# A change to a kernel

A Trainium2 kernel in Tile for eight cores. Each change is traced through the code before it is run; then its result is given, and at the end why.

## The inputs

From the reference program:

~~~python
D_MODEL = 2048
BATCH = 1
SEQ = 512
DEPTH = 1
CHUNK = 64
N_META = 16
PAD_LEAD = CHUNK - N_META
EPS = 1e-6
SSD_HEADS = 32
SSD_HEAD_DIM = 64
D_SSD = SSD_HEADS * SSD_HEAD_DIM
SSD_GROUPS = 8
SSD_HEADS_PER_GROUP = SSD_HEADS // SSD_GROUPS
D_STATE = 128
CONV_WIDTH = 4
D_CONV = D_SSD + 2 * SSD_GROUPS * D_STATE
ATT_Q_HEADS = 16
ATT_KV_HEADS = 4
ATT_REP = ATT_Q_HEADS // ATT_KV_HEADS
ATT_HEAD_DIM = 64
D_ATT = ATT_Q_HEADS * ATT_HEAD_DIM
D_KV = ATT_KV_HEADS * ATT_HEAD_DIM
WINDOW = 128
WINDOW_CHUNKS = WINDOW // CHUNK
BAND = (WINDOW_CHUNKS + 1) * CHUNK
ROPE_THETA = 10000.0
D_MIX = D_SSD + D_ATT
D_IN_PROJ = D_SSD + D_CONV + SSD_HEADS + D_ATT + 2 * D_KV + D_ATT
kernel_name = "hymba_ssd_swa_sink_streaming_layer"
_drawn_inputs = setup_float32
def setup_float32(seed: int = 0) -> dict:
    key = jax.random.key(0)
    ks = jax.random.split(key, 14)
    f32 = jnp.float32
    x = jax.random.normal(ks[0], (BATCH, SEQ, D_MODEL), f32)
    meta_tokens = jax.random.normal(ks[1], (N_META, D_MODEL), f32)
    norm_pre_w = 1.0 + 0.01 * jax.random.normal(ks[2], (DEPTH, D_MODEL), f32)
    w_in = jax.random.normal(ks[3], (DEPTH, D_MODEL, D_IN_PROJ), f32) * D_MODEL ** -0.5
    conv_w = jax.random.normal(ks[4], (DEPTH, CONV_WIDTH, D_CONV), f32) * CONV_WIDTH ** -0.5
    conv_b = 0.02 * jax.random.normal(ks[5], (DEPTH, D_CONV), f32)
    dt0 = jnp.exp(jax.random.uniform(ks[6], (DEPTH, SSD_HEADS), f32,
                                     minval=math.log(1e-3), maxval=math.log(1e-1)))
    dt_bias = dt0 + jnp.log(-jnp.expm1(-dt0))
    a_log = jnp.log(jax.random.uniform(ks[7], (DEPTH, SSD_HEADS), f32, minval=1.0, maxval=16.0))
    d_skip = 1.0 + 0.01 * jax.random.normal(ks[8], (DEPTH, SSD_HEADS), f32)
    ssd_norm_w = 1.0 + 0.01 * jax.random.normal(ks[9], (DEPTH, D_SSD), f32)
    attn_sinks = 0.5 * jax.random.normal(ks[10], (DEPTH, ATT_Q_HEADS), f32)
    w_out = jax.random.normal(ks[11], (DEPTH, D_MIX, D_MODEL), f32) * D_MIX ** -0.5
    norm_post_w = 1.0 + 0.01 * jax.random.normal(ks[12], (DEPTH, D_MODEL), f32)
    return {"x": x, "meta_tokens": meta_tokens, "norm_pre_w": norm_pre_w, "w_in": w_in,
            "conv_w": conv_w, "conv_b": conv_b, "dt_bias": dt_bias, "a_log": a_log,
            "d_skip": d_skip, "ssd_norm_w": ssd_norm_w, "attn_sinks": attn_sinks,
            "w_out": w_out, "norm_post_w": norm_post_w}
def setup_float32(seed=0):
    import zlib
    import numpy as np
    out = dict(_drawn_inputs(seed))
    spreads = {}
    factors = {'norm_pre_w': 5.152,
     'd_skip': 64.0,
     'ssd_norm_w': 63.424,
     'attn_sinks': 8.0,
     'norm_post_w': 46.9,
     'conv_b': 8.0}
    for name, (base, spread) in spreads.items():
        noise = np.random.default_rng([zlib.crc32(name.encode()), seed]).standard_normal(out[name].shape)
        drawn = base * np.exp(spread * noise) if base else spread * noise
        out[name] = __import__('jax').numpy.asarray(drawn.astype(out[name].dtype))
    for name, factor in factors.items():
        out[name] = (out[name] * factor).astype(out[name].dtype)
    return out
def setup_inputs():
    return {k: jnp.asarray(v).astype(jnp.bfloat16) for k, v in setup_float32(0).items()}
~~~

## The kernel

This version passes the check below.

~~~python
import ml_dtypes
import numpy as np
import concourse.bass as bass
from concourse import mybir
F32 = mybir.dt.float32
BF = mybir.dt.bfloat16
F16 = mybir.dt.float16
ACTF = mybir.ActivationFunctionType
ALU = mybir.AluOpType
AX = mybir.AxisListType
EPS = 1e-6
PIECES = ((0, 2), (2, 2), (4, 4))
MASKED = -1e30
SEM_M = len(PIECES)
SEM_S, SEM_G = SEM_M + 4, SEM_M + 8
NF = 10
NK = 16
NT = 4
META = 16
SEQ = 512
TOK = SEQ + META
C_Z, C_XS, C_B, C_C, C_DT, C_Q, C_K, C_V, C_G = 0, 2048, 4096, 5120, 6144, 6176, 7200, 7456, 7712
def input_shard_spec():
    eight = ("core_a", "core_b", "hbm")
    return {
        "dt_bias": (None, eight),
        "a_log": (None, eight),
        "d_skip": (None, eight),
        "attn_sinks": (None, eight),
        "ssd_norm_w": (None, eight),
    }
def _constants():
    p = np.arange(128)
    ident = np.eye(128)
    triu = (p[:, None] <= p[None, :]).astype(np.float64)
    strict = (p[:, None] > p[None, :]).astype(np.float64)
    late = p >= 64
    aug = np.zeros((128, 5, 3, NF))
    aug[:, NT, 2, 0] = np.where(p >= META, MASKED, 0.0)
    aug[:, 0, 0:2, 0] = 1.0
    for t in range(NT):
        aug[:, t, 2, 1 + 2 * t] = np.where(late, MASKED, 0.0)
        aug[:, t, 2, 2 + 2 * t] = np.where(late, 0.0, MASKED)
        aug[:, t, 0:2, 1 + 2 * t] = ~late[:, None]
        if t > 0:
            aug[:, t, 0:2, 2 * t] = late[:, None]
    one = np.concatenate([triu, strict, aug.reshape(128, -1)], 1)
    half = 32
    inv = 10000.0 ** (-np.arange(half) / half)
    pos = np.zeros((128, 5))
    for t in range(NT):
        pos[:, t] = META + 128 * t + p
    pos[:, 4] = p
    ang = pos[:, :, None] * inv[None, None, :]
    cos, sin = np.cos(ang), np.sin(ang)
    rope = np.concatenate([cos, -sin, sin], 2)
    same = p[:, None] // 8 == p[None, :] // 8
    b = ml_dtypes.bfloat16
    return ident.astype(b), one.astype(b), rope.reshape(128, -1).astype(np.float32), same.astype(np.float32)
def kernel(tc, ins, outs):
    nc = tc.nc
    out = outs[0]
    consts = [nc.inline_tensor(a, name=f"k_const{i}") for i, a in enumerate(_constants())]
    with (
        tc.sbuf_pool(name="sb", bufs=1) as sb,
        tc.sbuf_pool(name="wk", bufs=2) as wk,
        tc.psum_pool(name="ps", bufs=1) as ps,
    ):
        _body(tc, nc, ins, out, consts, sb, wk, ps)
def _body(tc, nc, ins, out, consts, sb, wk, ps):
    d_ident, d_one, d_rope, d_same = consts
    V, S, G, T = nc.vector, nc.scalar, nc.gpsimd, nc.tensor
    act = S.activation
    S.preload_act_table_set("exp_and_others")
    x = ins["x"][0]
    w_in = ins["w_in"][0].rearrange("(k p) c -> p k c", p=128)
    w_out = ins["w_out"][0]
    load = nc.sync.dma_start
    ident = sb.tile([128, 128], BF, name="ident")
    S.dma_start(out=ident[:], in_=d_ident[:, :])
    same = sb.tile([128, 128], F32, name="same")
    S.dma_start(out=same[:], in_=d_same[:, :])
    nw_rows = sb.tile([16, 128], BF, name="nw_rows")
    S.dma_start(out=nw_rows[:], in_=ins["norm_pre_w"][0].rearrange("(k p) -> k p", p=128))
    nw_own = sb.tile([8, 128], BF, name="nw_own")
    xs = sb.tile([128, 2, 1024], BF, name="xs")
    xm = sb.tile([128, 256], BF, name="xm")
    wz = sb.tile([128, NK, 260], BF, name="wz")
    wx = sb.tile([128, NK, 512], BF, name="wx")
    wq = sb.tile([128, NK, 384], BF, name="wq")
    wo = sb.tile([128, 8, 3, 256], BF, name="wo")
    xres = sb.tile([128, NT, 256], BF, name="xres")
    one = sb.tile([128, 256 + 15 * NF], BF, name="one")
    rope = sb.tile([128, 5, 96], F32, name="rope")
    rows = sb.tile([5, 512], BF, name="rows")
    small = sb.tile([128, 16], BF, name="small")
    wssd = sb.tile([128, 256], BF, name="wssd")
    wpost = sb.tile([128, 256], BF, name="wpost")
    pid = nc.sync.partition_id()
    tile_id = pid // 2
    half = pid % 2
    load(out=xs[:, 0, :], in_=x[bass.ds(tile_id * 128, 128), bass.ds(half * 1024, 1024)])
    load(out=xs[:, 1, :], in_=x[bass.ds(tile_id * 128, 128), bass.ds((pid + 1) % 2 * 1024, 1024)])
    load(out=nw_own[:], in_=ins["norm_pre_w"][0].rearrange("(k p) -> k p", p=128)[bass.ds(half * 8, 8), :])
    load(out=xm[:], in_=ins["meta_tokens"].rearrange("t (b c) -> (t b) c", b=8))
    def load_w(dst, col, n, unit, who=None):
        who = pid if who is None else who
        load(out=dst, in_=w_in[:, unit, bass.ds(col + who * n, n)])
    ha, hb, al = slice(0, 8), slice(8, 16), slice(0, 16)
    load_w(wz[:, ha, 0:256], C_Z, 256, ha)
    load_w(wz[:, hb, 0:256], C_Z, 256, hb)
    load_w(wz[:, :, 256:260], C_DT, 4, al)
    load(out=small[:, 0:4], in_=ins["dt_bias"][:, :].partition_broadcast(128))
    load(out=small[:, 4:8], in_=ins["a_log"][:, :].partition_broadcast(128))
    load(out=small[:, 8:12], in_=ins["d_skip"][:, :].partition_broadcast(128))
    load(out=small[:, 12:14], in_=ins["attn_sinks"][:, :].partition_broadcast(128))
    for lo, n, col in ((0, 256, 256), (C_B - 2048, 128, 0), (C_C - 2048, 128, 128)):
        load(out=rows[0:4, col:col + n], in_=ins["conv_w"][0][:, bass.ds(lo + pid * n, n)])
        load(out=rows[4:5, col:col + n], in_=ins["conv_b"][:, bass.ds(lo + pid * n, n)])
    load(out=wssd[:], in_=ins["ssd_norm_w"][:, :].partition_broadcast(128))
    load_w(wx[:, ha, 256:512], C_XS, 256, ha)
    load_w(wx[:, hb, 256:512], C_XS, 256, hb)
    load_w(wx[:, :, 0:128], C_B, 128, al)
    load(out=one[:], in_=d_one[:, :])
    load_w(wx[:, :, 128:256], C_C, 128, al)
    load_w(wq[:, :, 128:192], C_K, 64, al, pid // 2)
    load_w(wq[:, :, 192:256], C_V, 64, al, pid // 2)
    load_w(wq[:, :, 0:128], C_Q, 128, al)
    load(out=rope[:], in_=d_rope[:, :].rearrange("p (t c) -> p t c", t=5))
    load_w(wq[:, :, 256:384], C_G, 128, al)
    own = bass.ds(pid * 256, 256)
    w_ssd = w_out[0:2048, :].rearrange("(r i p) c -> p r i c", r=8, i=2)
    w_att = w_out[2048:3072, :].rearrange("(r p) c -> p r c", r=8)
    for i in range(2):
        load(out=wo[:, :, i, :], in_=w_ssd[:, :, i, own])
    load(out=wo[:, :, 2, :], in_=w_att[:, :, own])
    load(out=xres[:], in_=x.rearrange("(t p) c -> p t c", t=NT)[:, :, own])
    load(out=wpost[:], in_=ins["norm_post_w"][:, own].partition_broadcast(128))
    triu = one[:, 0:128]
    mhalf = sb.tile([128, 8], F32, name="mhalf")
    G.memset(mhalf[:], -0.5)
    def rsqrt(dst, src, scale, eps=EPS):
        n, m = src.shape
        V.tensor_scalar(dst, src, scale, eps, ALU.mult, ALU.add)
        G.tensor_tensor(dst, dst, mhalf[0:n, 0:m], ALU.pow)
    epsb = sb.tile([128, 1], F32, name="epsb")
    G.memset(epsb[:], EPS)
    qk = sb.tile([128, 5, 3, 128], BF, name="qk")
    G.memset(qk[:], 0.0)
    qkT = [sb.tile([128, 3, 128], BF, name=f"qkT{t}") for t in range(NT + 1)]
    vt = sb.tile([128, 5, 64], BF, name="vt")
    G.memset(vt[:, 0, :], 0.0)
    dtr = sb.tile([128, 5, 4], F32, name="dtr")
    G.memset(dtr[:, 4, :], 0.0)
    u = [sb.tile([128, 3 + TOK], F32, name=f"u{c}") for c in range(4)]
    for c in range(4):
        G.memset(u[c][:, 0:3], 0.0)
    def bank(tag, shape, dt=F32):
        return ps.tile(shape, dt, name=tag, tag=tag, bufs={"tp": 3, "acc": 2, "s": 3}[tag])
    nw = sb.tile([128, 24], F32, name="nw")
    pw = sb.tile([128, 4, 5], F32, name="pw")
    mine = [sb.tile([128, n, 128], BF, name=f"mine{i}") for i, (_, n) in enumerate(PIECES)]
    hn = [sb.tile([128, 8, n, 128], BF, name=f"hn{i}") for i, (_, n) in enumerate(PIECES)]
    hm = sb.tile([128, NK, META], BF, name="hm")
    gm = [sb.tile([128, 8, 384], BF, name=f"gm{t}") for t in range(NT)]
    gss = [sb.tile([128, 8, 1], F32, name=f"gss{t}") for t in range(NT)]
    gat = [sb.tile([128, 8, 256], BF, name=f"gat{t}") for t in range(NT)]
    scrap = sb.tile([128, 512], BF, name="scrap")
    KO = [(i, (h, j), h * 8 + lo + j) for i, (lo, n) in enumerate(PIECES) for h in range(2) for j in range(n)]
    def toks(i, kk, t=None):
        h, j = kk
        if t is None:
            return hn[i][:].rearrange("p (t h) j c -> p t h j c", h=2)[:, :, h, j, :]
        return hn[i][:, 2 * t + h, j, :]
    def pre_norm(cc):
        p = bank("tp", [128, 24], BF)
        T.transpose(p[:, 0:16], nw_rows[:], ident[0:16, 0:16])
        T.transpose(p[:, 16:24], nw_own[:], ident[0:8, 0:8])
        V.tensor_copy(nw[:], p[:])
        ss = wk.tile([128, 6], F32, name="ss")
        for h in range(2):
            act(scrap[:, 0:512], xs[:, h, 0:512], ACTF.Square, accum_out=ss[:, h:h + 1])
            V.scalar_tensor_tensor(scrap2[:, 0:512], xs[:, h, 512:1024], 1.0, xs[:, h, 512:1024], ALU.mult, ALU.mult, accum_out=ss[:, 2 + h:3 + h])
        act(scrap[:, 0:256], xm[:], ACTF.Square, accum_out=ss[:, 4:5])
        q = bank("s", [128, 1])
        T.matmul(q[:], same[:], ss[:, 4:5], start=True, stop=True)
        V.tensor_reduce(ss[:, 5:6], ss[:, 0:4], AX.X, ALU.add)
        r = wk.tile([128, 2], F32, name="prs")
        rsqrt(r[:, 0:1], ss[:, 5:6], 1.0 / 2048)
        rsqrt(r[:, 1:2], q[:], 1.0 / 2048)
        xn = sb.tile([128, 1024], BF, name="xn")
        xmn = sb.tile([128, 256], BF, name="xmn")
        V.tensor_scalar(xn[:, 0:512], xs[:, 0, 0:512], r[:, 0:1], None, ALU.mult)
        act(xn[:, 512:1024], xs[:, 0, 512:1024], ACTF.Copy, scale=r[:, 0:1])
        V.tensor_scalar(xmn[:], xm[:], r[:, 1:2], None, ALU.mult)
        for i, (lo, n) in enumerate(PIECES):
            p = bank("tp", [128, n, 128], BF)
            for j in range(n):
                T.transpose(p[:, j, :], xn[:, 128 * (lo + j):128 * (lo + j) + 128], ident[:])
            V.tensor_tensor(mine[i][:], p[:], nw[:, 16 + lo:16 + lo + n].unsqueeze(2).broadcast_to([128, n, 128]), ALU.mult)
            cc.remote_dma_broadcast_einops(hn[i][:].rearrange("p r k t -> p r (k t)"), mine[i][:].rearrange("p k t -> p (k t)"), remote_sem=cc.sems[i], repeat="R p f -> S p R f")
        p = bank("tp", [128, 2, 128], BF)
        for j in range(2):
            T.transpose(p[:, j, :], xmn[:, 128 * j:128 * j + 128], ident[:])
        w = nw[:, 0:16].rearrange("p (b j) -> p j b", j=2)
        V.tensor_tensor(
            hm[:].rearrange("p (b j) t -> p j b t", j=2), p[:].rearrange("p j (t b) -> p j b t", b=8),
            w.unsqueeze(3).broadcast_to([128, 2, 8, META]), ALU.mult)
        for i in range(len(PIECES)):
            cc.wait_inc(cc.sems[i], 16, acquire=[hn[i][:]])
    scrap2 = sb.tile([128, 512], BF, name="scrap2")
    def setup_params():
        p = bank("tp", [128, 4, 6], BF)
        for c in range(4):
            T.transpose(p[:, c, 0:5], rows[:, 128 * c:128 * c + 128], ident[0:5, 0:5])
        V.tensor_scalar(pw[:], p[:, :, 0:5], 0.5, None, ALU.mult)
    qkb, gate = {}, {}
    mix = [sb.tile([128, 3, 128], BF, name=f"mix{t}") for t in range(NT)]
    def setup_masks():
        G.tensor_copy(tri16[:], one[:, 0:256])
        G.tensor_copy(qk[:, :, :, 64:64 + NF], one[:, 256:].rearrange("p (t e f) -> p t e f", t=5, e=3))
    def project_q(t):
        n = 128 if t < NT else META
        lo = 0 if t < NT else 128
        if t < NT:
            p = bank("acc", [128, 256])
            for e, (i, kk, k) in enumerate(KO):
                T.matmul(p[:], toks(i, kk, t), wq[:, k, 0:256], start=e == 0, stop=e == NK - 1)
                if e in (3, 7, 11):
                    yield
        else:
            w = bank("s", [128, META])
            for k in range(NK):
                T.matmul(w[:], wq[:, k, 128:256], hm[:, k, :], start=k == 0, stop=k == NK - 1)
            kvT = sb.tile([128, META], BF, name="kvT")
            S.copy(kvT[:], w[:])
            yield
            p = bank("tp", [128, 256], BF)
            T.transpose(p[0:n, 128:256], kvT[:], ident[:])
        slot = t + 1 if t < NT else 0
        h0 = 0 if t < NT else 2
        nh = 3 - h0
        s = wk.tile([128, 3, 64], F32, name="qs")
        S.copy(s[0:n, h0:3, :].rearrange("p a c -> p (a c)"), p[0:n, lo:192])
        S.mul(vt[0:n, slot, :], p[0:n, 192:256], 0.5)
        q3 = s[0:n].rearrange("p h (e d) -> p h e d", e=2)[:, h0:3]
        a = wk.tile([128, 3, 2, 32], F32, name="ra")
        b = wk.tile([128, 3, 2, 32], F32, name="rb")
        r = rope[0:n, t, :].rearrange("p (f d) -> p f d", f=3)
        G.tensor_tensor(a[0:n, h0:3], q3, r[:, 0, :].unsqueeze(1).unsqueeze(1).broadcast_to([n, nh, 2, 32]), ALU.mult)
        for e in range(2):
            G.tensor_tensor(b[0:n, h0:3, e, :], q3[:, :, 1 - e, :], r[:, 1 + e, :].unsqueeze(1).broadcast_to([n, nh, 32]), ALU.mult)
        fl = lambda w: w[0:n].rearrange("p h e d -> p h (e d)")[:, h0:3, :]
        G.tensor_tensor(qk[0:n, t, h0:3, 0:64], fl(a), fl(b), ALU.add)
        yield
    def project_g(t):
        p = bank("acc", [128, 128])
        for e, (i, kk, k) in enumerate(KO):
            T.matmul(p[:], toks(i, kk, t), wq[:, k, 256:384], start=e == 0, stop=e == NK - 1)
            if e == 7:
                yield
        th = wk.tile([128, 128], F32, name="gth")
        act(th[:], p[:], ACTF.Tanh, scale=0.5)
        gt = wk.tile([128, 128], F32, name="ggt", bufs=4)
        V.scalar_tensor_tensor(gt[:], th[:], 1.0, p[:], ALU.add, ALU.mult)
        gate[t] = gt
        yield
    def project_dt_meta():
        p = bank("s", [128, 4])
        for k in range(NK):
            T.matmul(p[0:META, :], hm[:, k, :], wz[:, k, 256:260], start=k == 0, stop=k == NK - 1)
        V.tensor_tensor(dtr[0:META, 4, :], p[0:META, :], small[0:META, 0:4], ALU.add)
    dt = sb.tile([128, 5, 4], F32, name="dt")
    dA = sb.tile([128, 5, 4], F32, name="dA")
    dAh = sb.tile([128, 5, 4], F16, name="dAh")
    tri16 = sb.tile([128, 256], F16, name="tri16")
    ones16 = sb.tile([128, 128], F16, name="ones16")
    ecd = sb.tile([128, 2, 5, 4], F32, name="ecd")
    negsink = sb.tile([128, 2], F32, name="negsink")
    sink = sb.tile([128, 2], F32, name="sink")
    dsk = sb.tile([128, 2, 128], BF, name="dsk")
    G.memset(ones16[:], 1.0)
    def dt_batch():
        tmp = [sb.tile([128, 5, 4], F32, name=f"dtt{i}") for i in range(4)]
        aneg = sb.tile([128, 4], F32, name="aneg")
        act(aneg[:], small[:, 4:8], ACTF.Exp)
        bc = lambda ap: ap.unsqueeze(1).broadcast_to([128, 5, 4])
        V.scalar_tensor_tensor(tmp[1][:], dtr[:], -1.0, dtr[:], ALU.mult, ALU.max)
        act(tmp[2][:], tmp[1][:], ACTF.Exp, scale=-1.0)
        act(tmp[3][:], tmp[2][:], ACTF.Ln, bias=1.0)
        V.scalar_tensor_tensor(dt[:], dtr[:], 0.0, tmp[3][:], ALU.max, ALU.add)
        V.scalar_tensor_tensor(dA[:], dt[:], -1.0, bc(aneg[:]), ALU.mult, ALU.mult)
        V.tensor_scalar(dA[:], dA[:], -60000.0, None, ALU.max)
        V.tensor_copy(dAh[:], dA[:])
        V.tensor_copy(sink[:], small[:, 12:14])
        V.tensor_scalar(negsink[:], small[:, 12:14], -1.0, None, ALU.mult)
        for a in range(2):
            V.tensor_tensor(
                dsk[:, a, :].rearrange("p (r c) -> p r c", r=2),
                ident[:].rearrange("p (r c) -> p r c", r=2),
                small[:, 8 + 2 * a:10 + 2 * a].unsqueeze(2).broadcast_to([128, 2, 64]),
                ALU.mult,
            )
    def cums():
        p = bank("s", [128, 2, 5, 4])
        fl = lambda a: a.rearrange("p t r -> p (t r)")
        for i, m in enumerate((tri16[:, 0:128], ones16[:])):
            T.matmul(p[:, i].rearrange("p t r -> p (t r)"), m, fl(dAh[:]), start=True, stop=True)
        act(ecd[:], p[:], ACTF.Exp)
    xb = [sb.tile([128, TOK], BF, name=f"xb{c}") for c in range(4)]
    def project_x(c):
        p, pm = bank("acc", [128, SEQ]), bank("s", [128, META])
        for e, (i, kk, k) in enumerate(KO):
            w = wx[:, k, 128 * c:128 * c + 128]
            T.matmul(p[:], w, toks(i, kk), start=e == 0, stop=e == NK - 1)
            T.matmul(pm[:], w, hm[:, k, :], start=e == 0, stop=e == NK - 1)
            if e % 4 == 3 and e < NK - 1:
                yield
        S.copy(u[c][:, 3:19], pm[:])
        S.copy(u[c][:, 19:3 + TOK], p[:])
        v = wk.tile([128, TOK], F32, name="cv")
        act(v[:], u[c][:, 0:TOK], ACTF.Identity, scale=pw[:, c, 0:1], bias=pw[:, c, 4:5])
        for i in range(1, 4):
            V.scalar_tensor_tensor(v[:], u[c][:, i:i + TOK], pw[:, c, i:i + 1], v[:], ALU.mult, ALU.add)
        e = wk.tile([128, TOK], F32, name="ce", bufs=1)
        act(e[:], v[:], ACTF.Tanh)
        V.scalar_tensor_tensor(xb[c][:], e[:], 1.0, v[:], ALU.add, ALU.mult)
        yield
    st = {}
    def att1(t):
        e0 = 0 if t < NT else 2
        p = bank("tp", [128, 3, 128], BF)
        for e in range(e0, 3):
            T.transpose(p[:, e, :], qk[:, t, e, :], ident[:])
        S.copy(qkT[t][:, e0:3, :], p[:, e0:3, :])
    def att2(t):
        p = bank("s", [128, 2, 256])
        for h in range(2):
            for i, u_ in enumerate((t - 1 if t else NT, t)):
                T.matmul(p[:, h, 128 * i:128 * i + 128], qkT[t][:, h, :], qkT[u_][:, 2, :], start=True, stop=True, skip_group_check=True)
        mx = wk.tile([128, 2], F32, name="mx")
        V.tensor_reduce(mx[:], p[:], AX.X, ALU.max)
        nm = wk.tile([128, 2], F32, name="nm")
        V.scalar_tensor_tensor(nm[:], mx[:], -0.125, negsink[:], ALU.mult, ALU.min)
        st["sc", t] = p, nm
    def att2e(t):
        p, nm = st["sc", t]
        es = wk.tile([128, 2], F32, name="es")
        V.tensor_tensor(es[:], sink[:], nm[:], ALU.add)
        pe = wk.tile([128, 2, 256], BF, name="pe")
        rs = wk.tile([128, 2], F32, name="rs")
        for h in range(2):
            act(pe[:, h, :], p[:, h, :], ACTF.Exp, scale=0.125, bias=nm[:, h:h + 1], accum_out=rs[:, h:h + 1])
        act(es[:], es[:], ACTF.Exp)
        st["att", t] = pe, rs, es
    def att2b(t):
        pe, rs, es = st["att", t]
        V.tensor_tensor(rs[:], rs[:], es[:], ALU.add)
        rd = wk.tile([128, 2], F32, name="rd", bufs=4)
        V.reciprocal(rd[:], rs[:])
        st["att", t] = pe, rd
    def att3(t):
        pe = st["att", t][0]
        p = bank("tp", [128, 4, 128], BF)
        for h in range(2):
            for i in range(2):
                T.transpose(p[:, 2 * h + i, :], pe[:, h, 128 * i:128 * i + 128], ident[:])
        pt = wk.tile([128, 4, 128], BF, name="pt")
        S.copy(pt[:], p[:])
        st["pt", t] = pt
    def att4(t):
        _, rd = st["att", t]
        pt = st["pt", t]
        p = bank("s", [128, 2, 64])
        for h in range(2):
            for i in range(2):
                T.matmul(p[:, h, :], pt[:, 2 * h + i, :], vt[:, t + i, :], start=i == 0, stop=i == 1)
        for h in range(2):
            V.scalar_tensor_tensor(mix[t][:, 2, 64 * h:64 * h + 64], p[:, h, :], rd[:, h:h + 1], gate[t][:, 64 * h:64 * h + 64], ALU.mult, ALU.mult)
    zg = sb.tile([128, NT, 256], F32, name="zg")
    zp = {}
    def project_z(t, pieces):
        if 0 in pieces:
            zp[t] = bank("acc" if t < 2 else "s", [128, 260])
        p = zp[t]
        for e, (i, kk, k) in enumerate(KO):
            if i in pieces:
                T.matmul(p[:], toks(i, kk, t), wz[:, k, :], start=e == 0, stop=e == NK - 1)
        if len(PIECES) - 1 not in pieces:
            return
        th = wk.tile([128, 256], F32, name="zth")
        act(th[:], p[:, 0:256], ACTF.Tanh, scale=0.5)
        V.tensor_tensor(dtr[:, t, :], p[:, 256:260], small[:, 0:4], ALU.add)
        V.scalar_tensor_tensor(zg[:, t, :], th[:], 1.0, p[:, 0:256], ALU.add, ALU.mult)
    E = [sb.tile([128, 4, 128], BF, name=f"E{t}") for t in range(NT)]
    hst = [sb.tile([128, 4, 64], F32, name=f"h{t}") for t in range(NT)]
    hsb = [sb.tile([128, 256], BF, name=f"hb{t}") for t in range(NT)]
    def seg(t):
        rh = wk.tile([128, 4, 128], F16, name="seg")
        for r in range(4):
            V.tensor_scalar(rh[:, r, :], triu, dA[:, t, r:r + 1], None, ALU.mult)
        p = bank("s", [128, 4, 128])
        T.matmul(p[:].rearrange("p r l -> p (r l)"), tri16[:, 128:256], rh[:].rearrange("p r l -> p (r l)"), start=True, stop=True)
        act(E[t][:], p[:], ACTF.Exp)
    bx = lambda ap, n=128: ap.unsqueeze(2).broadcast_to([n, 4, 64])
    def ssd_meta():
        n = META
        rh = wk.tile([128, 2, 4], BF, name="mrh")
        p = bank("s", [128, 4])
        T.matmul(p[0:n, :], tri16[0:n, 128:128 + n], dAh[0:n, 4, :], start=True, stop=True)
        de = wk.tile([128, 4], F32, name="mde")
        act(de[0:n, :], p[0:n, :], ACTF.Exp)
        V.tensor_tensor(de[0:n, :], de[0:n, :], dt[0:n, 4, :], ALU.mult)
        q = bank("tp", [128, 3, 128], BF)
        for i, c in enumerate((2, 3, 0)):
            T.transpose(q[0:n, i, :], xb[c][:, 0:n], ident[:])
        xd = wk.tile([128, 256], BF, name="mxd")
        V.tensor_tensor(xd[0:n, :].rearrange("p (r c) -> p r c", r=4), q[0:n, 0:2, :].rearrange("p a (r c) -> p (a r) c", r=2), bx(de[0:n, :], n), ALU.mult)
        bt = wk.tile([128, 128], BF, name="mbt")
        V.tensor_copy(bt[0:n, :], q[0:n, 2, :])
        st["meta"] = bt, xd
    def ssd_meta2():
        n = META
        bt, xd = st["meta"]
        p2 = bank("s", [128, 256])
        T.matmul(p2[:], bt[0:n, :], xd[0:n, :], start=True, stop=True)
        V.tensor_copy(hst[0][:].rearrange("p r c -> p (r c)"), p2[:])
        S.copy(hsb[0][:], p2[:])
    def ssd1(t):
        lo = META + 128 * t
        w = bank("tp", [128, 512])
        q = w[:, 0:192].bitcast(BF).rearrange("p (i c) -> p i c", i=3)
        p = w[:, 256:384]
        for i, c in enumerate((2, 3, 0) if t < NT - 1 else (2, 3)):
            T.transpose(q[:, i, :], xb[c][:, lo:lo + 128], ident[:])
        T.matmul(p, xb[0][:, lo:lo + 128], xb[1][:, lo:lo + 128], start=True, stop=True)
        xd = wk.tile([128, 256], BF, name="xd")
        V.tensor_tensor(xd[:].rearrange("p (r c) -> p r c", r=4), q[:, 0:2, :].rearrange("p a (r c) -> p (a r) c", r=2), bx(dt[:, t, :]), ALU.mult)
        bt = xe = None
        if t < NT - 1:
            bt = wk.tile([128, 128], BF, name="bt")
            V.tensor_copy(bt[:], q[:, 2, :])
            xe = wk.tile([128, 256], BF, name="xe")
            G.tensor_tensor(xe[:].rearrange("p (r c) -> p r c", r=4), xd[:].rearrange("p (r c) -> p r c", r=4), E[t][:, :, 127:128].broadcast_to([128, 4, 64]), ALU.mult)
        cb = wk.tile([128, 128], BF, name="cb")
        V.tensor_tensor(cb[:], p, triu, ALU.mult)
        M = wk.tile([128, 4, 128], BF, name="M")
        V.tensor_tensor(M[:], E[t][:], cb[:].unsqueeze(1).broadcast_to([128, 4, 128]), ALU.mult)
        st["ssd", t] = xd, bt, xe, M
    def ssd2a(t):
        _, bt, xe, _ = st["ssd", t]
        p2 = bank("s", [128, 256])
        T.matmul(p2[:], bt[:], xe[:], start=True, stop=True)
        for r in range(4):
            V.scalar_tensor_tensor(hst[t + 1][:, r, :], hst[t][:, r, :], ecd[:, 1, t, r:r + 1], p2[:, 64 * r:64 * r + 64], ALU.mult, ALU.add)
    def ssd2h(t):
        S.copy(hsb[t][:], hst[t][:].rearrange("p r c -> p (r c)"))
    def ssd2(t):
        lo = META + 128 * t
        xd, _, _, M = st["ssd", t]
        p = bank("s", [128, 2, 256])
        for a in range(2):
            T.matmul(p[:, 0, 128 * a:128 * a + 128], xb[2 + a][:, lo:lo + 128], dsk[:, a, :], start=True, stop=False, skip_group_check=True)
            for r in (2 * a, 2 * a + 1):
                T.matmul(p[:, 0, 64 * r:64 * r + 64], M[:, r, :], xd[:, 64 * r:64 * r + 64], start=False, stop=True, skip_group_check=True)
        T.matmul(p[:, 1, :], xb[1][:, lo:lo + 128], hsb[t][:], start=True, stop=True, skip_group_check=True)
        y = yt[t][:, 0:256]
        y4 = y.rearrange("p (r c) -> p r c", r=4)
        V.tensor_tensor(y4, p[:, 1, :].rearrange("p (r c) -> p r c", r=4), bx(ecd[:, 0, t, :]), ALU.mult)
        V.tensor_tensor(y, y, p[:, 0, :], ALU.add)
        V.tensor_tensor(y, y, zg[:, t, :], ALU.mult)
        s1 = wk.tile([128, 2], F32, name="s1", bufs=3)
        st["rms", t] = y, s1
    def rms1(t):
        y, s1 = st["rms", t]
        act(scrap[:, 0:257], yt[t][:], ACTF.Square, scale=1.0 / 16, accum_out=s1[:, 0:1])
        G.tensor_tensor(s1[:, 1:2], s1[:, 0:1], mhalf[:, 0:1], ALU.pow)
    def rms2(t):
        y, s1 = st["rms", t]
        V.scalar_tensor_tensor(mix[t][:, 0:2, :].rearrange("p a c -> p (a c)"), y, s1[:, 1:2], wssd[:], ALU.mult, ALU.mult)
    yt = [sb.tile([128, 257], F32, name=f"y{t}") for t in range(NT)]
    for t in range(NT):
        G.memset(yt[t][:, 256:257], 16 * (4 * EPS) ** 0.5)
    mixT = [sb.tile([128, 3, 128], BF, name=f"mixT{t}") for t in range(NT)]
    def ssd3(t, cc):
        mx = mix[t]
        q = bank("tp", [128, 3, 128], BF)
        for i in range(3):
            T.transpose(q[:, i, :], mx[:, i, :], ident[:])
        S.copy(mixT[t][:], q[:])
        cc.remote_dma_broadcast_einops(gm[t][:], mixT[t][:].rearrange("p i c -> p (i c)"), remote_sem=cc.sems[SEM_M + t], repeat="R p f -> S p R f")
        cc.wait_inc(cc.sems[SEM_M + t], 16, acquire=[gm[t][:]])
    fin = [sb.tile([128, 256], BF, name=f"fin{t}") for t in range(NT)]
    def out_proj(t, cc):
        p = bank("acc" if t < 2 else "s", [128, 256])
        for r in range(8):
            for i in range(3):
                T.matmul(p[:], gm[t][:, r, 128 * i:128 * i + 128], wo[:, r, i, :], start=r + i == 0, stop=r == 7 and i == 2)
            if r in (1, 3, 5):
                yield
        s2 = wk.tile([128, 1], F32, name="s2", bufs=4)
        act(scrap[:, 256:512], p[:], ACTF.Square, accum_out=s2[:, 0:1])
        cc.remote_dma_broadcast_einops(gss[t][:], s2[:, 0:1], remote_sem=cc.sems[SEM_S + t], repeat="R p f -> S p R f")
        cc.wait_inc(cc.sems[SEM_S + t], 16, acquire=[gss[t][:]])
        st["fin", t] = p
        yield
    def scale(t):
        p = st["fin", t]
        r = wk.tile([128, 3], F32, name="frs", bufs=4)
        o = wk.tile([128, 256], F32, name="o", bufs=4)
        if t != 2:
            V.tensor_tensor(o[:], p[:], wpost[:], ALU.mult)
        V.tensor_reduce(r[:, 0:1], gss[t][:].rearrange("p r f -> p (r f)"), AX.X, ALU.add)
        if t < 2:
            rsqrt(r[:, 2:3], r[:, 0:1], 1.0 / 2048)
        else:
            act(r[:, 1:2], r[:, 0:1], ACTF.Sqrt, scale=1.0 / 2048, bias=epsb[:])
        if t == 2:
            V.tensor_tensor(o[:], p[:], wpost[:], ALU.mult)
        if t > 1:
            V.reciprocal(r[:, 2:3], r[:, 1:2])
        st["sc3", t] = o, r
    def finish(t, cc):
        o, r = st["sc3", t]
        V.scalar_tensor_tensor(fin[t][:], o[:], r[:, 2:3], xres[:, t, :], ALU.mult, ALU.add)
        cc.remote_dma_broadcast_einops(gat[t][:], fin[t][:], remote_sem=cc.sems[SEM_G + t], repeat="R p f -> S p R f")
        cc.wait_inc(cc.sems[SEM_G + t], 16, acquire=[gat[t][:]])
        nc.sync.dma_start(out=out[0, 128 * t:128 * t + 128, :], in_=gat[t][:].rearrange("p r c -> p (r c)"))
    def warm(n):
        p = bank("s", [128, 512])
        for _ in range(n):
            T.matmul(p[:], ident[:], xs[:, 0, 0:512], start=True, stop=True)
    def weave(gen, pieces):
        for _ in gen:
            if pieces:
                for f in pieces.pop(0):
                    f()
    def P(f, *a):
        return lambda: f(*a)
    PE, POOL, DVE, ACT = (getattr(mybir.EngineType, e) for e in ("PE", "Pool", "DVE", "Activation"))
    with tc.collective(
        replica_groups=[list(range(8))],
        shared_outs=[h[:].rearrange("p r k t -> p r (k t)") for h in hn] + [g[:] for g in gm + gss + gat],
        sems=SEM_G + NT,
    ) as cc:
        with tc.manual_schedule(engines={PE}):
            pre_norm(cc)
            warm(5)
            for i in range(len(PIECES)):
                for t in range(NT):
                    project_z(t, (i,))
            project_dt_meta()
            setup_params()
            dt_batch()
            setup_masks()
            weave(project_x(2), [])
            weave(project_x(3), [[P(cums)], [P(seg, 0)]])
            weave(project_x(0), [[P(seg, 1)], [], [P(seg, 2)]])
            weave(project_x(1), [[], [P(seg, 3)]])
            q4 = project_q(4)
            next(q4)
            weave(project_q(0), [[], [P(next, q4)], [], []])
            weave(project_g(0), [[P(ssd_meta)], [P(att1, 4)]])
        with tc.manual_schedule(engines={PE, POOL, DVE, ACT}):
            weave(project_q(1), [[P(ssd_meta2)], [P(att1, 0)], [P(ssd1, 0)], [P(att2, 0)]])
            weave(project_g(1), [[P(att2e, 0), P(ssd2a, 0), P(ssd2, 0)], [P(att2b, 0), P(ssd1, 1)]])
            weave(project_q(2), [[P(att3, 0)], [P(att1, 1), P(ssd2h, 1)], [P(rms1, 0)], [P(rms2, 0), P(att4, 0), P(att2, 1)]])
            weave(project_g(2), [[P(att2e, 1), P(ssd1, 2)], []])
            weave(project_q(3), [[P(ssd3, 0, cc), P(att2b, 1), P(ssd2, 1)], [P(att3, 1), P(ssd2a, 1)], [P(att1, 2), P(rms1, 1)], [P(ssd2h, 2), P(rms2, 1), P(att4, 1), P(att2, 2)]])
            weave(project_g(3), [[P(att2e, 2), P(ssd1, 3)], []])
            weave(out_proj(0, cc), [[P(ssd3, 1, cc), P(att2b, 2), P(ssd2, 2)], [P(att3, 2), P(att1, 3), P(ssd2a, 2), P(rms1, 2)], [P(att2, 3), P(rms2, 2), P(att4, 2), P(ssd2h, 3)], [P(att2e, 3), P(ssd2, 3)]])
            weave(out_proj(1, cc), [[P(ssd3, 2, cc), P(att2b, 3), P(att3, 3)], [P(rms1, 3), P(scale, 0)], [P(rms2, 3), P(att4, 3)], [P(ssd3, 3, cc), P(finish, 0, cc)]])
            weave(out_proj(2, cc), [[P(scale, 1), P(finish, 1, cc), P(S.preload_act_table_set, "sqrt_and_others")], [], [], []])
            weave(out_proj(3, cc), [[], [], [P(scale, 2)], []])
            finish(2, cc)
            scale(3)
            finish(3, cc)
~~~

## The check

Each version is built for the chip and then run in the instruction-level simulator with its race detector on. The run must end, and the outputs must be finite and agree with the reference within bounds. A version can fail by a data race, a semaphore race, a deadlock, NaN or inf, wrong values, a read of memory that it has not written, or a refusal by the build. The simulator fills memory that was never written with NaN and refuses most reads of bytes that still belong to an earlier tile. Tile gives a tile its slot at its first write; tiles of one tag take their slots in the order in which the code first writes them, while other ready work may be reordered; a deadlock over slots is found when the kernel is built.

## Change 1, to the kernel above

~~~diff
--- before.py
+++ after.py
@@ -12,7 +12,7 @@
 PIECES = ((0, 2), (2, 2), (4, 4))
 MASKED = -1e30
 SEM_M = len(PIECES)
-SEM_S, SEM_G = SEM_M + 4, SEM_M + 8
+SEM_S, SEM_G, SEM_X = SEM_M + 4, SEM_M + 8, SEM_M + 12
 NF = 10
 NK = 16
 NT = 4
@@ -23,6 +23,7 @@
 def input_shard_spec():
     eight = ("core_a", "core_b", "hbm")
     return {
+        "x": (None, ("core_a", "core_b"), None),
         "dt_bias": (None, eight),
         "a_log": (None, eight),
         "d_skip": (None, eight),
@@ -76,6 +77,10 @@
     w_in = ins["w_in"][0].rearrange("(k p) c -> p k c", p=128)
     w_out = ins["w_out"][0]
     load = nc.sync.dma_start
+    xs = sb.tile([128, 2048], BF, name="xs")
+    load(out=xs[:, 0:1024], in_=x[:, 0:1024])
+    S.dma_start(out=xs[:, 1024:2048], in_=x[:, 1024:2048])
+    pid_v, pid_s = V.partition_id(), S.partition_id()
     ident = sb.tile([128, 128], BF, name="ident")
     S.dma_start(out=ident[:], in_=d_ident[:, :])
     same = sb.tile([128, 128], F32, name="same")
@@ -83,13 +88,12 @@
     nw_rows = sb.tile([16, 128], BF, name="nw_rows")
     S.dma_start(out=nw_rows[:], in_=ins["norm_pre_w"][0].rearrange("(k p) -> k p", p=128))
     nw_own = sb.tile([8, 128], BF, name="nw_own")
-    xs = sb.tile([128, 2, 1024], BF, name="xs")
     xm = sb.tile([128, 256], BF, name="xm")
     wz = sb.tile([128, NK, 260], BF, name="wz")
     wx = sb.tile([128, NK, 512], BF, name="wx")
     wq = sb.tile([128, NK, 384], BF, name="wq")
     wo = sb.tile([128, 8, 3, 256], BF, name="wo")
-    xres = sb.tile([128, NT, 256], BF, name="xres")
+    xres = sb.tile([128, 8, 256], BF, name="xres")
     one = sb.tile([128, 256 + 15 * NF], BF, name="one")
     rope = sb.tile([128, 5, 96], F32, name="rope")
     rows = sb.tile([5, 512], BF, name="rows")
@@ -97,10 +101,7 @@
     wssd = sb.tile([128, 256], BF, name="wssd")
     wpost = sb.tile([128, 256], BF, name="wpost")
     pid = nc.sync.partition_id()
-    tile_id = pid // 2
     half = pid % 2
-    load(out=xs[:, 0, :], in_=x[bass.ds(tile_id * 128, 128), bass.ds(half * 1024, 1024)])
-    load(out=xs[:, 1, :], in_=x[bass.ds(tile_id * 128, 128), bass.ds((pid + 1) % 2 * 1024, 1024)])
     load(out=nw_own[:], in_=ins["norm_pre_w"][0].rearrange("(k p) -> k p", p=128)[bass.ds(half * 8, 8), :])
     load(out=xm[:], in_=ins["meta_tokens"].rearrange("t (b c) -> (t b) c", b=8))
     def load_w(dst, col, n, unit, who=None):
@@ -134,7 +135,6 @@
     for i in range(2):
         load(out=wo[:, :, i, :], in_=w_ssd[:, :, i, own])
     load(out=wo[:, :, 2, :], in_=w_att[:, :, own])
-    load(out=xres[:], in_=x.rearrange("(t p) c -> p t c", t=NT)[:, :, own])
     load(out=wpost[:], in_=ins["norm_post_w"][:, own].partition_broadcast(128))
     triu = one[:, 0:128]
     mhalf = sb.tile([128, 8], F32, name="mhalf")
@@ -178,9 +178,10 @@
         T.transpose(p[:, 16:24], nw_own[:], ident[0:8, 0:8])
         V.tensor_copy(nw[:], p[:])
         ss = wk.tile([128, 6], F32, name="ss")
+        scrap2 = E[0][:].rearrange("p r l -> p (r l)")
         for h in range(2):
-            act(scrap[:, 0:512], xs[:, h, 0:512], ACTF.Square, accum_out=ss[:, h:h + 1])
-            V.scalar_tensor_tensor(scrap2[:, 0:512], xs[:, h, 512:1024], 1.0, xs[:, h, 512:1024], ALU.mult, ALU.mult, accum_out=ss[:, 2 + h:3 + h])
+            act(scrap[:, 0:512], xs[:, 1024 * h:1024 * h + 512], ACTF.Square, accum_out=ss[:, h:h + 1])
+            V.scalar_tensor_tensor(scrap2[:, 0:512], xs[:, 1024 * h + 512:1024 * h + 1024], 1.0, xs[:, 1024 * h + 512:1024 * h + 1024], ALU.mult, ALU.mult, accum_out=ss[:, 2 + h:3 + h])
         act(scrap[:, 0:256], xm[:], ACTF.Square, accum_out=ss[:, 4:5])
         q = bank("s", [128, 1])
         T.matmul(q[:], same[:], ss[:, 4:5], start=True, stop=True)
@@ -190,8 +191,8 @@
         rsqrt(r[:, 1:2], q[:], 1.0 / 2048)
         xn = sb.tile([128, 1024], BF, name="xn")
         xmn = sb.tile([128, 256], BF, name="xmn")
-        V.tensor_scalar(xn[:, 0:512], xs[:, 0, 0:512], r[:, 0:1], None, ALU.mult)
-        act(xn[:, 512:1024], xs[:, 0, 512:1024], ACTF.Copy, scale=r[:, 0:1])
+        V.tensor_scalar(xn[:, 0:512], xs[:, bass.ds(pid_v % 2 * 1024, 512)], r[:, 0:1], None, ALU.mult)
+        act(xn[:, 512:1024], xs[:, bass.ds(pid_s % 2 * 1024 + 512, 512)], ACTF.Copy, scale=r[:, 0:1])
         V.tensor_scalar(xmn[:], xm[:], r[:, 1:2], None, ALU.mult)
         for i, (lo, n) in enumerate(PIECES):
             p = bank("tp", [128, n, 128], BF)
@@ -206,9 +207,10 @@
         V.tensor_tensor(
             hm[:].rearrange("p (b j) t -> p j b t", j=2), p[:].rearrange("p j (t b) -> p j b t", b=8),
             w.unsqueeze(3).broadcast_to([128, 2, 8, META]), ALU.mult)
+        cc.remote_dma_broadcast_einops(xres[:], xs[:].rearrange("p (s c) -> p s c", s=8), remote_sem=cc.sems[SEM_X], rearrange="R p S c -> S p R c")
+        cc.wait_inc(cc.sems[SEM_X], 16, acquire=[xres[:]])
         for i in range(len(PIECES)):
             cc.wait_inc(cc.sems[i], 16, acquire=[hn[i][:]])
-    scrap2 = sb.tile([128, 512], BF, name="scrap2")
     def setup_params():
         p = bank("tp", [128, 4, 6], BF)
         for c in range(4):
@@ -522,14 +524,14 @@
         st["sc3", t] = o, r
     def finish(t, cc):
         o, r = st["sc3", t]
-        V.scalar_tensor_tensor(fin[t][:], o[:], r[:, 2:3], xres[:, t, :], ALU.mult, ALU.add)
+        V.scalar_tensor_tensor(fin[t][:], o[:], r[:, 2:3], xres[:, 2 * t, :], ALU.mult, ALU.add)
         cc.remote_dma_broadcast_einops(gat[t][:], fin[t][:], remote_sem=cc.sems[SEM_G + t], repeat="R p f -> S p R f")
         cc.wait_inc(cc.sems[SEM_G + t], 16, acquire=[gat[t][:]])
         nc.sync.dma_start(out=out[0, 128 * t:128 * t + 128, :], in_=gat[t][:].rearrange("p r c -> p (r c)"))
     def warm(n):
         p = bank("s", [128, 512])
         for _ in range(n):
-            T.matmul(p[:], ident[:], xs[:, 0, 0:512], start=True, stop=True)
+            T.matmul(p[:], ident[:], xs[:, 0:512], start=True, stop=True)
     def weave(gen, pieces):
         for _ in gen:
             if pieces:
@@ -540,8 +542,8 @@
     PE, POOL, DVE, ACT = (getattr(mybir.EngineType, e) for e in ("PE", "Pool", "DVE", "Activation"))
     with tc.collective(
         replica_groups=[list(range(8))],
-        shared_outs=[h[:].rearrange("p r k t -> p r (k t)") for h in hn] + [g[:] for g in gm + gss + gat],
-        sems=SEM_G + NT,
+        shared_outs=[h[:].rearrange("p r k t -> p r (k t)") for h in hn] + [g[:] for g in gm + gss + gat + [xres]],
+        sems=SEM_X + 1,
     ) as cc:
         with tc.manual_schedule(engines={PE}):
             pre_norm(cc)
~~~

### Trace

1. The hunks in order.
 - `SEM_X = SEM_M + 12` adds a semaphore index.
 - `"x": (None, ("core_a", "core_b"), None)` shards the sequence dimension of x.
 - `xs` becomes `[128, 2048]`, loaded by one sync and one scalar DMA; `pid_v, pid_s` are new.
 - The old `xs` tile goes, and `xres` grows to `[128, 8, 256]`.
 - `tile_id` and two dynamic loads go; the `xres` load goes.
 - `scrap2` becomes a view of `E[0]`; the square sums use flat column ranges.
 - `xn` is cut with register offsets on Vector and Scalar.
 - A remote exchange fills `xres`, with a wait on `SEM_X`; the old `scrap2` tile goes.
 - `finish` reads `xres[:, 2 * t, :]`; `warm` reads `xs[:, 0:512]`.
 - `shared_outs` gains `xres`; `sems=SEM_X + 1`.

2. Does the shard hold the rows that this core needs? The existing spec cuts `dt_bias` (32 heads) over `("core_a", "core_b", "hbm")` into eight, and the same core takes `C_DT + pid * 4` from `w_in`. So pid runs with core_a major and hbm minor. The architecture page of the Trainium skill gives two cores to one HBM domain, so hbm has size 2 and core_a × core_b has size 4. Then x is cut in 512 / 4 = 128 rows, and the block index is pid // 2, which is the removed `tile_id`. `x = ins["x"][0]` is `[128, 2048]`, so `x[:, 0:1024]` and `x[:, 1024:2048]` are in bounds and cover `xs` completely. The mesh's definition is not printed; this reading is the one that agrees with the head slices.

3. Are the sums of squares complete? For h = 0, Scalar takes columns 0..511 and Vector 512..1023; for h = 1, 1024..1535 and 1536..2047. Columns 0 to 3 of `ss` are written and reduced by `ss[:, 0:4]`. Column 4 still comes from `xm`. Every column of the row is counted once, whatever the parity of pid.

4. Does `xn` get the columns that belong to `half`? Formerly `xs[:, 0, :]` was loaded from `half * 1024`. Now for pid 0, Vector reads columns 0..511 and Scalar 512..1023. For pid 5, Vector reads 1024..1535 and Scalar 1536..2047, the largest end being 2048. `nw_own` is still cut with `half * 8`, so the weights match. Each register belongs to the engine that uses it: `pid_v` from `V.partition_id()`, `pid_s` from `S.partition_id()`. The offsets are multiples of 1024 bytes in a bf16 tile, aligned, and only the free dimension moves. Both operands are in SBUF. A dynamic slice lies within `xs`, and both loads of `xs` precede it in the dataflow, so the generated waits cover it.

5. Is `E[0]` usable as `scrap2`? The name `E` is assigned in `_body` after `def pre_norm`, but `pre_norm(cc)` is called at the bottom, so the closure is bound. `[128, 4, 128]` bf16 flattens to 512 columns, exactly the written range. The next writer is `act(E[t][:], p[:], ACTF.Exp)` in `seg(0)`, a different engine over the same tile; that write-after-write on one tile is tracked and gets a semaphore. `seg` writes all 512 columns before `ssd1(0)` reads them, so no junk survives. The removed `scrap2` has no other reader: `rms1` and `out_proj` use `scrap`.

6. Does the space close? Growth is small, but the total is near the limit, so it is summed per partition with 32-byte padding.
 - From `xs` through `wpost`, with `xres` at 4096: 64,096.
 - `mhalf`, `epsb`, `qk`, `qkT`, `vt`, `dtr`: 8,480, giving 72,576.
 - `u` 8,576, `nw` and `pw` 192, `mine` 2,048, `hn` 16,384, `hm` 512: 100,288.
 - `gm` 24,576, `gss` 128, `gat` 16,384, `scrap` 1,024: 142,400.
 - `mix` 3,072, `kvT` 32, the dt group with `dtt` and `aneg` 2,176: 147,680.
 - `xb` 4,224, `zg` 4,096, `E` 4,096, `hst` 4,096, `hsb` 2,048: 166,240.
 - `yt` 4,224, `mixT` 3,072, `fin` 2,048, `xn` and `xmn` 2,560: 178,144.
 - The `wk` pool: `ss` and `prs` 128, `qs`/`ra`/`rb` 4,608, `gth` 1,024, `ggt` 2,048, `cv` 4,224, `ce` 2,112, the softmax smalls 384, `pe`, `pt`, `zth`, `seg` 8,192, the meta tiles 1,664, `xd`/`bt`/`xe`/`cb`/`M` 5,120, `s1`/`s2`/`frs` 352, `o` 4,096: 33,952.
 The total is 212,096 bytes. The SBUF page gives about 208 KiB usable after the descriptor scratch, 212,992 bytes. The margin is 896 bytes. A separate `scrap2` of 1,024 would have gone over, which the reuse of `E[0]` avoids. Small constants that the builder may place are not printed, so a thin risk stays.

7. Does the exchange deliver the residual? The source view is `[p, s, c]` with s = 8 and c = 256; 8 × 256 = 2048 matches. Under "R p S c -> S p R c", receiver S gets in `xres[:, R, :]` the columns 256·S.. of sender R's rows. Sender R holds row tile R // 2. For t = 0 slot 0 gives tile 0; t = 1 slot 2 gives tile 1; t = 3 slot 6 gives tile 3. The columns are pid·256.., equal to the old `own`. Slots 2t + 1 hold duplicates that nothing reads. The values and the shape `[128, 256]` agree with `finish`.

8. Is the arrival ordered with the read? `cc.wait_inc(cc.sems[SEM_X], 16, acquire=[xres[:]])` precedes any `finish`. Index 15 is used only by this exchange; SEM_G + 3 = 14 is the largest earlier one, and `sems` is 16. Each receiver again has eight senders, as with the `repeat` exchanges that also wait for 16. How the builder divides increments for the `rearrange` form is not printed. The local DMA into `xres` is gone, so no local writer competes with remote writes, and `xres` is in `shared_outs`. The source `xs` is never rewritten after its loads, so late sends read settled bytes.

9. Can the new wait block? It is placed after this core's own three piece sends and its own `SEM_X` send. Every core sends before waiting, and the send's data depend only on the two loads of `xs`. No circle arises, even if the waits share one queue; the `hn` waits merely come behind it.

10. `warm` reads `xs[:, 0:512]`, a 512-column bf16 moving operand into one fp32 bank, with the result unused. The PSUM tags and their order are unaltered.

11. Weighing: no certain fault was met. The risks are the 896-byte margin and the `rearrange` form, whose increments are unseen. The riskiest new access is the `finish` read of `xres[:, 2 * t, :]`, closed by the `SEM_X` wait with its `acquire`. The forecast is that the version passes.

Verdict before the run: it passes the check (chance of passing: 77 in 100).

### Result

The version passed the check.

## Why change 1 passed

A near version was refused by the build:

~~~text
ValueError: Not enough space for pool "wk" with 33.15625 kb per partition, max_allocated=0 in MemoryType.SB. There was 32.875 kb per partition left
Pool allocated at kernel.py:77
~~~

From that version to this one:

~~~diff
--- before.py
+++ after.py
@@ -179,4 +179,5 @@
         V.tensor_copy(nw[:], p[:])
         ss = wk.tile([128, 6], F32, name="ss")
+        scrap2 = E[0][:].rearrange("p r l -> p (r l)")
         for h in range(2):
             act(scrap[:, 0:512], xs[:, 1024 * h:1024 * h + 512], ACTF.Square, accum_out=ss[:, h:h + 1])
@@ -211,5 +212,4 @@
         for i in range(len(PIECES)):
             cc.wait_inc(cc.sems[i], 16, acquire=[hn[i][:]])
-    scrap2 = sb.tile([128, 512], BF, name="scrap2")
     def setup_params():
         p = bank("tp", [128, 4, 6], BF)
~~~

The tightest place is SBUF space. The change doubles `xres` to `[128, 8, 256]`, 2,048 bytes more per partition, and removes the 1,024-byte `scrap2` tile.

In the near version `scrap2 = sb.tile([128, 512], BF, name="scrap2")` still stood. Its build stopped with pool `wk` asking for 33.15625 kb (33,952 bytes) while 32.875 kb (33,664) was left, 288 bytes short. Removing `scrap2` gives back 1,024, so this version has 736 bytes to spare. The rule comes from the message: a pool must fit in what is left of the partition.

`scrap2 = E[0][:].rearrange("p r l -> p (r l)")` takes the tile's place. It holds the same 512 bf16 columns, which only receive products that nothing reads. `act(E[t][:], p[:], ACTF.Exp)` rewrites all of `E[0]` before `ssd1(0)` reads it, and Tile orders the two writes of one tile.

Another new access, `xres[:, 2 * t, :]` in `finish`, waits for 16 on `SEM_X` through `acquire=[xres[:]]`. That wait only declares the count; the later read waits for it. Eight senders adding 2 each make 16, and slot 2t holds tile t's rows in this core's columns.

On a chip. No chip run of this version is shown, and a pass in the simulator leaves that open.

The trace in hindsight. The forecast was right; step 6 decided it. Its pool sum of 33,952 bytes equals the message's 33.15625 kb.

Step 6, "The margin is 896 bytes", is false: 33,664 + 1,024 − 33,952 leaves 736. Its tile sum of 178,144 recounts, so these tiles and the pool had 160 bytes less than its 212,992; no printed line says whether the limit is lower or the builder places something of its own. Step 11 repeats the false 896.

Step 9, "the hn waits merely come behind it", is false: `wait_inc` by default executes nothing and holds no engine.

Step 2's reading of the mesh was a guess and step 8 left the `rearrange` increments open; the pass, with 2 per sender, settles both. Step 6's doubt over space is settled by the build.

To carry over. When a change enlarges a buffer in a nearly full SBUF, add up every tile in bytes, and check that a scratch tile moved onto another tile is fully rewritten there before that tile's first real read.
